# A change to a kernel

A Trainium2 kernel in Tile. Each change is traced through the code before it is run; then its result is given, and at the end why.

## The inputs

From the reference program:

~~~python
D_MODEL = 1024
BATCH = 1
SEQ = 512
DEPTH = 2
N_MEM = 256
DA_HEADS = 4
DA_HEAD_DIM = 64
DA_V_DIM = 2 * DA_HEAD_DIM
DA_WIDTH = DA_HEADS * DA_V_DIM
LRU_WIDTH = 512
LRU_BLOCKS = 8
LRU_BLOCK = LRU_WIDTH // LRU_BLOCKS
LRU_C = 8.0
CONV_WIDTH = 4
CONV_LEFT = 2
CONV_RIGHT = 1
MIX_WIDTH = DA_WIDTH + LRU_WIDTH
IN_WIDTH = 3 * DA_WIDTH + 2 * LRU_WIDTH
ROPE_THETA = 500000.0
ROPE_DIM = DA_HEAD_DIM // 4
X_HEADS = 4
X_HEAD_DIM = D_MODEL // X_HEADS
D_FF = 4 * D_MODEL
Q_BLOCK = 128
EPS = 1e-6
kernel_name = "hybrid_diffattn_rglru_memory_encoder"
_drawn_inputs = setup_inputs
def setup_inputs(seed: int = 0) -> dict:
    key = jax.random.key(seed)
    ks = iter(jax.random.split(key, 64))
    f32 = jnp.float32
    def nrm(shape, scale):
        return jax.random.normal(next(ks), shape, f32) * scale
    def gain(shape):
        return 1.0 + 0.02 * jax.random.normal(next(ks), shape, f32)
    u = jax.random.uniform(next(ks), (DEPTH, 2, LRU_WIDTH), f32, 0.9, 0.999)
    a0 = u ** (1.0 / LRU_C)
    lru_a_param = jnp.log(a0) - jnp.log1p(-a0)
    offs = jax.random.randint(next(ks), (BATCH, 1), 0, 1024, dtype=jnp.int32)
    positions = jnp.arange(SEQ, dtype=jnp.int32)[None, :] + offs
    return {
        "x": nrm((BATCH, SEQ, D_MODEL), 1.0),
        "mem": nrm((BATCH, N_MEM, D_MODEL), 1.0),
        "positions": positions,
        "g_mix": gain((DEPTH, D_MODEL)),
        "w_in": nrm((DEPTH, D_MODEL, IN_WIDTH), D_MODEL ** -0.5),
        "da_lq1": nrm((DEPTH, DA_HEAD_DIM), 0.1),
        "da_lk1": nrm((DEPTH, DA_HEAD_DIM), 0.1),
        "da_lq2": nrm((DEPTH, DA_HEAD_DIM), 0.1),
        "da_lk2": nrm((DEPTH, DA_HEAD_DIM), 0.1),
        "da_subln_g": gain((DEPTH, DA_V_DIM)),
        "lru_conv_w": nrm((DEPTH, CONV_WIDTH, LRU_WIDTH), CONV_WIDTH ** -0.5),
        "lru_conv_b": nrm((DEPTH, LRU_WIDTH), 0.01),
        "lru_w_r": nrm((DEPTH, 2, LRU_BLOCKS, LRU_BLOCK, LRU_BLOCK), LRU_BLOCK ** -0.5),
        "lru_b_r": nrm((DEPTH, 2, LRU_BLOCKS, LRU_BLOCK), 0.01),
        "lru_w_i": nrm((DEPTH, 2, LRU_BLOCKS, LRU_BLOCK, LRU_BLOCK), LRU_BLOCK ** -0.5),
        "lru_b_i": nrm((DEPTH, 2, LRU_BLOCKS, LRU_BLOCK), 0.01),
        "lru_a_param": lru_a_param,
        "lru_norm_g": gain((DEPTH, LRU_WIDTH)),
        "w_out": nrm((DEPTH, MIX_WIDTH, D_MODEL), MIX_WIDTH ** -0.5),
        "g_xq": gain((DEPTH, D_MODEL)),
        "g_mem": gain((DEPTH, D_MODEL)),
        "xa_wq": nrm((DEPTH, D_MODEL, D_MODEL), D_MODEL ** -0.5),
        "xa_wk": nrm((DEPTH, D_MODEL, D_MODEL), D_MODEL ** -0.5),
        "xa_wv": nrm((DEPTH, D_MODEL, D_MODEL), D_MODEL ** -0.5),
        "xa_wo": nrm((DEPTH, D_MODEL, D_MODEL), D_MODEL ** -0.5),
        "g_mlp": gain((DEPTH, D_MODEL)),
        "mlp_w1": nrm((DEPTH, D_MODEL, D_FF), D_MODEL ** -0.5),
        "mlp_w2": nrm((DEPTH, D_FF, D_MODEL), D_FF ** -0.5),
        "g_final": gain((D_MODEL,)),
    }
def setup_inputs(seed=0):
    import zlib
    import numpy as np
    out = dict(_drawn_inputs(seed))
    spreads = {}
    factors = {'da_lq2': 8.0,
     'da_subln_g': 4.642,
     'lru_b_r': 8.0,
     'lru_b_i': 8.0,
     'lru_norm_g': 4.228,
     'g_xq': 8.0,
     'g_mem': 8.0,
     'g_mlp': 2.695,
     'g_final': 2.751}
    for name, (base, spread) in spreads.items():
        noise = np.random.default_rng([zlib.crc32(name.encode()), seed]).standard_normal(out[name].shape)
        drawn = base * np.exp(spread * noise) if base else spread * noise
        out[name] = __import__('jax').numpy.asarray(drawn.astype(out[name].dtype))
    for name, factor in factors.items():
        out[name] = (out[name] * factor).astype(out[name].dtype)
    return out
~~~

## The kernel

This version passes the check below. Parts that the changes do not touch are left out, as marked.

~~~python
# ... lines 1 to 10 stand in the diff
AF = mybir.ActivationFunctionType
ALU = mybir.AluOpType
AX = mybir.AxisListType
P = 128
S = 512
D = 1024
KD = D // P
NMEM = 256
DEPTH = 2
EPS = 1e-6
T_FM = 0
# ... lines 22 to 29 left out
T_G = 124
NT = 126
# ... lines 32 to 37 stand in the diff
               ("conv_b", 4), ("b_r", 8), ("b_i", 8), ("norm_g", 4), ("subln", 1),
               ("lq", 2), ("lk", 2)):
# ... lines 40 to 43 left out
P_A = P_FINAL + 8
NPAR = P_A + DEPTH * 8
# ... lines 46 to 48 left out
def _parts(v, n, bits=12):
    out = []
    for _ in range(n):
        e = math.floor(math.log2(abs(v))) - (bits - 1)
        p = round(v / 2.0 ** e) * 2.0 ** e
# ... lines 54 to 96 stand in the diff
    def split_scaled(dst_hi, dst_lo, src, sc):
        A.activation(dst_hi, src, AF.Copy, scale=sc)
# ... lines 99 to 149 stand in the diff
            self.acc, self.last, self.n = None, None, 0
        def add(self, ch, n=S):
            sq = T()
            A.activation(sq[:, :n], ch, AF.Square)
            if self.last is not None:
                if self.acc is None:
                    self.acc = self.last
                else:
                    V.tensor_tensor(self.acc[:, :n], self.acc[:, :n], self.last[:, :n], op=ALU.add)
# ... lines 159 to 176 stand in the diff
        hi, lo = R(), R()
        split_scaled(hi, lo, x[c], pc(l, gname, c))
        nrm.add(x[c])
# ... lines 180 to 187 stand in the diff
            V.tensor_scalar_mul(ang[:, :, f], pf, INV_FREQ[f])
        MAGIC = 12582912.0
# ... lines 190 to 212 left out
        V.tensor_tensor(k0, k0, tmp, op=ALU.add)
        V.tensor_scalar_mul(tmp, tmp, -1.0)
        for kk, s in ((k0, pi2[1]), (k1, c11 * pi2[2]), (k2, c22 * pi2[3]), (k0, pi2[2]),
                      (k1, c11 * pi2[3]), (k0, pi2[3])):
# ... lines 217 to 232 stand in the diff
            V.tensor_tensor(Cv[:, :, j, 0:8], cs, rb8, op=ALU.mult)
            V.tensor_copy(Cv[:, :, j, 8:16], Cv[:, :, j, 0:8])
            V.tensor_copy(Cv[:, :, j, 16:64], rb48)
            V.tensor_tensor(Sv[:, :, j, 8:16], sn, rb8, op=ALU.mult)
            V.tensor_scalar_mul(Sv[:, :, j, 0:8], Sv[:, :, j, 8:16], -1.0)
# ... lines 238 to 255 stand in the diff
        V.tensor_tensor(e, z, z, op=ALU.mult)
        V.tensor_scalar_mul(q, e, 1.0 / 17.0)
        for k in (15, 13, 11, 9, 7, 5, 3):
            V.scalar_tensor_tensor(q, q, 1.0 / k, e, op0=ALU.add, op1=ALU.mult)
# ... lines 260 to 267 stand in the diff
    SHUF = [(i + 8 if i < 8 else i - 8) if i < 16 else i for i in range(32)]
    def v_products(l, xget):
        pms = [MM(), MM(), MM(), AT()]
        for t in range(4):
            hi, lo = weight(l, T_V + t)
            for k2 in range(2):
                k = 2 * t + k2
                xh, xl = xget(k)
                wh = hi[:, k2 * S:(k2 + 1) * S]
# ... lines 277 to 285 stand in the diff
        for c in range(4):
            hi, lo = R(), R()
            split_scaled(hi, lo, pms[c], rt[:, c:c + 1])
            out.append((hi, lo))
        return out
# ... lines 291 to 297 stand in the diff
        cc = T()
        A.activation(cc, xb[:, 0:S], AF.Identity, scale=pc(l, "conv_w", c), bias=pc(l, "conv_b", c))
# ... lines 300 to 302 left out
        ch, cl = R(), R()
        split(ch, cl, cc)
        return cc, ch, cl
    def lru_pair(l, pr, conv, neg, posi):
        gh, gl = weight(l, T_G + pr)
        gs = {}
        for c2 in range(2):
            c = 2 * pr + c2
            cc, ch, cl = conv[c]
            for d in range(2):
# ... lines 313 to 323 stand in the diff
                yield
        av = {}
        for c2 in range(2):
            for d in range(2):
# ... lines 328 to 335 stand in the diff
        yield
        ys = []
        for c2 in range(2):
# ... lines 339 to 345 stand in the diff
                else:
                    V.tensor_tensor_scan(t[:, ::-1], a[:, ::-1], u[:, ::-1], 0.0,
                                         op0=ALU.mult, op1=ALU.add)
# ... lines 349 to 352 left out
    def lru_gelu(l, c, xs, rb, y):
        pm = MM()
# ... lines 355 to 361 stand in the diff
        for y in ys:
            nrm.add(y)
# ... lines 364 to 371 left out
    def qk_one(l, t, xs, Cr, Sr, scale):
        pm = MM()
# ... lines 374 to 376 left out
        V.tensor_tensor(q, pm, Cr, op=ALU.mult)
        G.tensor_tensor(sh, sh, Sr, op=ALU.mult)
        V.tensor_tensor(q, q, sh, op=ALU.add)
        hi, lo = R(), R()
        if scale is None:
            split(hi, lo, q)
        else:
            A.activation(hi, q, AF.Copy, scale=scale)
# ... lines 385 to 391 stand in the diff
        dm(out=b(m0[64:128, :]), in_=b(ql[0:64, :]))
        dm(out=b(m1[0:64, :]), in_=b(ql[64:128, :]))
        dm(out=b(m1[64:128, :]), in_=b(qh[64:128, :]))
        yield
        kh, kl = qk_one(l, T_FM + 2 * h + 1, xs, Cr, Sr, None)
        s0, s1 = R(), R()
        dm(out=b(s0[0:64, :]), in_=b(kh[0:64, :]))
        dm(out=b(s0[64:128, :]), in_=b(kh[0:64, :]))
        dm(out=b(s1[0:64, :]), in_=b(kh[64:128, :]))
# ... lines 401 to 455 stand in the diff
            h = self.h
            pth, ptl = self.pt.pop(half)
            oo = self.o[:, half * 256:(half + 1) * 256]
# ... lines 459 to 476 stand in the diff
            y = rsqrt_small(ms, 4, "dn")
            V.tensor_tensor(y, y, r1, op=ALU.mult)
# ... lines 479 to 488 left out
    def residual_fm(l, t, xs, c, order=range(KD)):
        pm = MM()
        gemm_fm(l, t, xs, pm, order)
        V.tensor_tensor(x[c], x[c], pm, op=ALU.add)
# ... lines 493 to 502 stand in the diff
        if not mem_st:
            nrm = Norm()
# ... lines 505 to 515 stand in the diff
        ms = []
        for k2 in range(4):
            hi, lo = R(), R()
# ... lines 519 to 524 left out
        for h in range(4):
            pm = MM()
# ... lines 527 to 537 left out
        pms = [[MM(), MM()], [MM(), AT()]]
        for k in range(8):
            hi, lo = weight(l, T_VX + k)
            mh, ml = ms[k]
            for c in range(2):
# ... lines 543 to 551 stand in the diff
        for c in range(2):
# ... lines 553 to 560 left out
    def x_q(l, h, xs, rb, out):
        for i in range(2):
            pm = MM()
# ... lines 564 to 567 left out
            split(hi, lo, t)
            out.append((hi, lo))
            yield
# ... lines 571 to 577 stand in the diff
            sc = AT()
            for qq in range(2):
                qc = 2 * half + qq
                o = sc[:, qq * 256:(qq + 1) * 256]
                for i in range(2):
# ... lines 583 to 597 stand in the diff
                V.tensor_scalar_mul(e[:, qq * 256:(qq + 1) * 256], e[:, qq * 256:(qq + 1) * 256], su[:, qq:qq + 1])
            self.e[half] = e
# ... lines 600 to 611 stand in the diff
            for i in range(2):
                pm = AT()
                for m in range(2):
# ... lines 615 to 623 stand in the diff
            return out
    def mlp1(l, bk, xs, rb):
        hid = []
        for i in range(8):
            pm = MM()
# ... lines 629 to 654 left out
    for l in range(DEPTH):
        cat = [None] * 8
        heads = {}
        pms = v_products(l, first_x if l == 0 else (lambda k: xs[k]))
        rt, rb = finish_norm(nrm)
# ... lines 660 to 664 left out
        Cr, Sr = rope_tables(sn, cs, rt)
        nlam, gsub = lam_col(l)
        conv += [lru_conv(l, c, xs, rb) for c in range(1, 4)]
        heads[0] = drain(qk_head(l, 0, xs, Cr, Sr))
        ys = drain(lru_pair(l, 0, conv, neg, posi))
        heads[1] = drain(qk_head(l, 1, xs, Cr, Sr))
        ys += drain(lru_pair(l, 1, conv, neg, posi))
# ... lines 672 to 682 left out
        def fill(n=1):
# ... lines 684 to 720 left out
        rt, rb = finish_norm(nrm)
        ox = []
        qs = []
        drain(x_q(l, 0, xs, rb, qs))
# ... lines 725 to 741 left out
        rt, rb = finish_norm(nrm)
        hid = mlp1(l, 0, xs, rb)
        for bk in range(4):
# ... lines 745 to 748 left out
            for m in range(8):
                residual_fm(l, T_W2 + 8 * bk + m, hid, m)
                if bk == 3:
                    if l + 1 < DEPTH:
                        xs[m] = prep_x(l + 1, "g_mix", m, nrm)
                    else:
                        nrm.add(x[m])
            hid = nxt
    rt, rb = finish_norm(nrm)
# ... lines 758 to 764 stand in the diff
def _layout(i):
    f = {n: np.asarray(v) for n, v in i.items()}
# ... lines 767 to 773 left out
    tiles = []
    for l in range(DEPTH):
        wi = f["w_in"][l]
        q, k, v, xb, gb = (wi[:, 512 * j:512 * (j + 1)] for j in range(5))
# ... lines 778 to 784 left out
    W = np.concatenate(tiles, 0)
    def cols(v):
        return v.reshape(-1, P).T
    par = np.zeros((P, NPAR), np.float32)
    for l in range(DEPTH):
# ... lines 790 to 804 left out
        par[:, P_A + 8 * l:P_A + 8 * l + 8] = cols(f["lru_a_param"][l])
# ... lines 806 to 812 stand in the diff
    }
# ... lines 814 to 825 left out
~~~

## The check

Each version is built for the chip and then run in the instruction-level simulator with its race detector on. The run must end, and the outputs must be finite and agree with the reference within bounds. A version can fail by a data race, a semaphore race, a deadlock, NaN or inf, wrong values, a read of memory that it has not written, or a refusal by the build. The simulator fills memory that was never written with NaN and refuses most reads of bytes that still belong to an earlier tile. Tile gives a tile its slot at its first write; tiles of one tag take their slots in the order in which the code first writes them, while other ready work may be reordered; a deadlock over slots is found when the kernel is built. The race detector takes semaphore waits and drains, with what follows from them, as order. Queue order serves between TensorE's matmuls and transposes, except in the row-tile case below; on another engine it does not order a compute instruction's write after an earlier compute instruction's read, whatever the distance. It also counts as data races, when nothing orders them, two engines on one PSUM bank and 32-partition quadrant, reads included; two matmuls from different row tiles of one tiling mode into one bank and quadrant; and two Pool instructions in which different Q7 cores both read or both write the same 16 partitions, the cores being counted from each operand's start partition. A wait on an engine's compute instruction covers its earlier compute instructions. Most reads of SBUF or PSUM bytes last written under another tensor's name are refused, padding included.

## Change 1, to the kernel above

~~~diff
--- before.py
+++ after.py
@@ -1,10 +1,11 @@
+import bisect
+import heapq
 import math
-from contextlib import ExitStack
+from contextlib import ExitStack, contextmanager
 import numpy as np
 import concourse.bass as bass
 import concourse.tile as tile
 from concourse import mybir
-from concourse.masks import make_identity
 F32 = mybir.dt.float32
 F32R = mybir.dt.float32r
 I32 = mybir.dt.int32
@@ -32,6 +33,9 @@
 NRAW = 3
 NR = 50
 NTMP = 15
+NSM = 40
+SPLIT_AHEAD = 8.0
+LOAD_AHEAD = 20.0
 PC = {}
 _o = 0
 for _n, _w in (("g_mix", 8), ("g_xq", 8), ("g_mem", 8), ("g_mlp", 8), ("conv_w", 16),
@@ -54,43 +58,297 @@
         out.append(p)
         v -= p
     return out
+class _View:
+    def __init__(self, root, chain=(), box=None, shape=None, plain=True):
+        self.root, self.chain, self.plain = root, chain, plain
+        self.shape = list(shape)
+        self.box = box
+    def __getitem__(self, key):
+        if not isinstance(key, tuple):
+            key = (key,)
+        box, shape = list(self.box), []
+        for d, n in enumerate(self.shape):
+            k = key[d] if d < len(key) else slice(None)
+            if isinstance(k, int):
+                a, z = k, k + 1
+            else:
+                a, z, st = k.indices(n)
+                if st < 0:
+                    a, z = z + 1, a + 1
+                shape.append(z - a)
+            if self.plain and d < 2:
+                box[2 * d], box[2 * d + 1] = self.box[2 * d] + a, self.box[2 * d] + z
+        plain = self.plain and all(not isinstance(k, int) for k in key)
+        return _View(self.root, self.chain + (("__getitem__", (key,), {}),), box, shape, plain)
+    def _then(self, name, *a, shape=None, plain=False, **k):
+        return _View(self.root, self.chain + ((name, a, k),), self.box, shape or self.shape, plain)
+    def bitcast(self, dt):
+        return self._then("bitcast", dt, plain=self.plain)
+    def unsqueeze(self, d):
+        return self._then("unsqueeze", d, shape=self.shape[:d] + [1] + self.shape[d:])
+    def to_broadcast(self, shape):
+        return self._then("to_broadcast", shape, shape=list(shape))
+    def split_free(self, *dims):
+        names = [f"d{i}" for i in range(len(dims))]
+        return self._then("rearrange", f"p ({' '.join(names)}) -> p {' '.join(names)}",
+                          shape=[self.shape[0], *dims], **dict(zip(names[:-1], dims)))
+    def real(self):
+        v = self.root.tile
+        for name, a, k in self.chain:
+            v = getattr(v, name)(*a, **k)
+        return v
+class _Root:
+    def __init__(self, tag, shape, dtype, name):
+        self.tag, self.shape, self.dtype, self.name = tag, list(shape), dtype, name
+        self.log, self.left, self.tile, self.slot, self.end = [], 0, None, None, 0.0
+class _Op:
+    __slots__ = ("eng", "calls", "dur", "key", "idx", "npred", "succ", "ready", "roots", "new",
+                 "table", "start", "end", "bytes", "preds")
+class _Engine:
+    def __init__(self, plan, name):
+        self.plan, self.name = plan, name
+    def __getattr__(self, method):
+        return lambda *a, **k: self.plan.record(self.name, method, a, k)
+class Plan:
+    LAT = 0.2
+    LOOK = 0.15
+    TABLE = 1.283
+    SETS = {"Exp": "exp", "Tanh": "exp", "Sigmoid": "sig", "Sqrt": "sqrt",
+            "Gelu_apprx_tanh": "gelu", "Sin": "sin"}
+    def __init__(self, nc, tags):
+        self.nc, self.tags = nc, tags
+        self.ops, self.roots, self.cur = [], [], None
+        self.t = 0.0
+        self.lead = 0.0
+        self.run = [None, [], []]
+        self.engines = {"pe": nc.tensor, "dve": nc.vector, "act": nc.scalar, "pool": nc.gpsimd, "sp": nc.sync}
+    def engine(self, name):
+        return _Engine(self, name)
+    def tile(self, tag, shape, dtype):
+        r = _Root(tag, shape, dtype, f"{tag}_{len(self.roots)}")
+        self.roots.append(r)
+        return _View(r, (), [0, shape[0], 0, shape[1]], shape)
+    @contextmanager
+    def group(self):
+        self.cur = "open"
+        yield
+        self.cur = None
+    @contextmanager
+    def ahead(self, us):
+        old, self.lead = self.lead, us
+        yield
+        self.lead = old
+    def cost(self, eng, m, a, k):
+        out = a[0] if a else k["out"]
+        n = 1
+        for d in out.shape[1:]:
+            n *= d
+        if eng == "pe":
+            if m == "transpose":
+                return 0.115
+            f32 = a[1].root.dtype == F32
+            return 0.21 if n < 64 else n * (0.00168 if f32 else 0.000422)
+        if eng == "act":
+            t = 0.093 + n * 0.000833
+            t += 0.093 * sum(isinstance(k.get(x), _View) for x in ("scale", "bias", "accum_out"))
+            return t
+        if eng == "dve":
+            if m == "tensor_tensor_scan":
+                return 1.12
+            if m == "tensor_scalar_mul":
+                return 0.06 + n * 0.00055
+            return 0.067 + n * 0.00105
+        if eng == "pool":
+            return 0.1 + n * (0.0022 if m != "memset" else 0.001)
+        return 0.06
+    def record(self, eng, m, a, k):
+        allv = [v for v in (*a, *k.values()) if isinstance(v, _View)]
+        out = [v for v in (a[0] if a else k["out"], k.get("accum_out")) if isinstance(v, _View)]
+        op = self.cur
+        if not isinstance(op, _Op):
+            op = _Op()
+            op.eng, op.calls, op.dur, op.idx = eng, [], 0.0, len(self.ops)
+            op.succ, op.roots, op.new, op.ready, op.preds = {}, [], [], 0.0, set()
+            op.table, op.bytes = None, 0
+            op.key = self.t - self.lead
+            self.ops.append(op)
+            if self.cur == "open":
+                self.cur = op
+        assert op.eng == eng
+        op.calls.append((m, a, k))
+        c = self.cost(eng, m, a, k)
+        op.dur += c
+        if eng == "pe":
+            self.t += c
+        if m == "dma_start":
+            v = out[0] if out else k["in_"]
+            op.bytes = 4
+            for d in v.shape:
+                op.bytes *= d
+        if m == "activation":
+            op.table = self.SETS.get(str(a[2]).split(".")[-1])
+            if op.table:
+                if op.table != self.run[0]:
+                    self.run = [op.table, [], self.run[1]]
+                op.preds.update(self.run[2])
+                self.run[1].append(op)
+        for v in allv:
+            w = any(v is o for o in out)
+            r, b = v.root, v.box
+            if r not in op.roots:
+                op.roots.append(r)
+                r.left += 1
+                if not r.log:
+                    op.new.append(r)
+            for o, ob, ow in r.log:
+                if o is not op and (w or ow) and b[0] < ob[1] and ob[0] < b[1] and b[2] < ob[3] and ob[2] < b[3]:
+                    op.preds.add(o)
+            if w and b[0] <= 0 and b[2] <= 0 and b[1] >= r.shape[0] and b[3] >= r.shape[1]:
+                r.log = [e for e in r.log if e[0] is op]
+            r.log.append((op, b, w))
+    def schedule(self):
+        ops = self.ops
+        for op in ops:
+            op.preds.discard(op)
+            op.npred = len(op.preds)
+            for p in op.preds:
+                p.succ[op] = None
+        slots = {t: [0.0] * n for t, (_, n, _) in self.tags.items()}
+        waiting = {t: [] for t in self.tags}
+        for op in ops:
+            for r in op.new:
+                if r.tag in slots:
+                    heapq.heappush(waiting[r.tag], (op.key, op.idx))
+        placed = set()
+        free_at = {e: 0.0 for e in self.engines}
+        cand = {e: [] for e in self.engines}
+        bus, table = 0.0, None
+        for op in ops:
+            if op.npred == 0:
+                bisect.insort(cand[op.eng], (op.key, op.idx))
+        order, left = [], len(ops)
+        choice = {}
+        def look(e):
+            best, smin, tries = [], 1e18, 0
+            for key, idx in cand[e]:
+                op = ops[idx]
+                st = max(free_at[e], op.ready)
+                ok = True
+                need = {}
+                for r in op.new:
+                    if r.tag in slots:
+                        need[r.tag] = need.get(r.tag, 0) + 1
+                for tag, n in need.items():
+                    fr = sorted(slots[tag])[:n]
+                    st = max(st, fr[-1])
+                    w = waiting[tag]
+                    while w and w[0][1] in placed:
+                        heapq.heappop(w)
+                    if st >= 1e17:
+                        ok = False
+                    elif w and w[0][1] != idx:
+                        spare = sum(s < 1e17 for s in slots[tag]) - n
+                        if spare < self.tags[tag][2]:
+                            ok = False
+                tries += 1
+                if ok:
+                    if op.table and op.table != table:
+                        pass
+                    best.append((st, key, idx))
+                    smin = min(smin, st)
+                if tries >= 60 and best:
+                    break
+            if not best:
+                return None
+            lim = smin + self.LOOK
+            return min(((k, i, s) for s, k, i in best if s <= lim))
+        dirty = set(self.engines)
+        while left:
+            for e in dirty:
+                choice[e] = look(e)
+            dirty = set()
+            pick = min(((c[2], e) for e, c in choice.items() if c), default=None)
+            if pick is None:
+                raise RuntimeError("no instruction can be placed: " + str(
+                    {t: sum(s < 1e17 for s in v) for t, v in slots.items()}))
+            e = pick[1]
+            key, idx, st = choice[e]
+            op = ops[idx]
+            cand[e].remove((key, idx))
+            dur = op.dur
+            if op.table and op.table != table:
+                dur += self.TABLE
+                table = op.table
+            op.start = st
+            if op.bytes:
+                free_at[e] = st + dur
+                bus = max(bus, st) + op.bytes / 330e3
+                op.end = bus + 1.8
+            else:
+                free_at[e] = op.end = st + dur
+            order.append(op)
+            left -= 1
+            dirty.add(e)
+            for r in op.new:
+                placed.add(idx)
+                if r.tag in slots:
+                    s = slots[r.tag]
+                    j = min(range(len(s)), key=s.__getitem__)
+                    s[j], r.slot = 1e18, j
+            for r in op.roots:
+                r.left -= 1
+                r.end = max(r.end, op.end + self.LAT)
+                if r.left == 0 and r.tag in slots:
+                    slots[r.tag][r.slot] = r.end
+                    dirty.update(self.engines)
+            if op.new:
+                dirty.update(self.engines)
+            for s in op.succ:
+                s.npred -= 1
+                s.ready = max(s.ready, op.end + (self.LAT if s.eng != e else 0.06))
+                if s.npred == 0:
+                    bisect.insort(cand[s.eng], (s.key, s.idx))
+                    dirty.add(s.eng)
+        self.makespan = max(o.end for o in ops)
+        return order
+    def emit(self, tc, order):
+      with tc.manual_schedule():
+        for op in order:
+            for r in op.roots:
+                if r.tile is None:
+                    pool, n, _ = self.tags[r.tag] if r.tag in self.tags else (self.tags["cst"][0], 1, 0)
+                    r.tile = pool.tile(list(r.shape), r.dtype, tag=r.tag if r.tag in self.tags else r.name,
+                                       bufs=n, name=r.name)
+            for m, a, k in op.calls:
+                a = [v.real() if isinstance(v, _View) else v for v in a]
+                k = {n: v.real() if isinstance(v, _View) else v for n, v in k.items()}
+                getattr(self.engines[op.eng], m)(*a, **k)
 def trunk(tc, ctx, xT, memT, pos, W, par, outT):
     nc = tc.nc
-    V, A, G, PE = nc.vector, nc.scalar, nc.gpsimd, nc.tensor
     cst = ctx.enter_context(tc.tile_pool(name="cst", bufs=1))
-    sm = ctx.enter_context(tc.tile_pool(name="sm", bufs=4))
-    rp = ctx.enter_context(tc.tile_pool(name="rp", bufs=NR))
-    wp = ctx.enter_context(tc.tile_pool(name="wp", bufs=3))
-    tp = ctx.enter_context(tc.tile_pool(name="tp", bufs=NTMP))
-    pp = ctx.enter_context(tc.tile_pool(name="pp", bufs=4))
-    ps = ctx.enter_context(tc.tile_pool(name="ps", bufs=2, space=bass.MemoryType.PSUM))
-    cnt = [0]
-    def nm(s):
-        cnt[0] += 1
-        return f"{s}_{cnt[0]}"
-    def R(shape=(P, S)):
-        return rp.tile(list(shape), F32R, tag="r", name=nm("r"))
+    sb = ctx.enter_context(tc.tile_pool(name="sb", bufs=1))
+    ps = ctx.enter_context(tc.tile_pool(name="ps", bufs=1, space=bass.MemoryType.PSUM))
+    plan = Plan(nc, {
+        "cst": (cst, 1, 0),
+        "r": (sb, NR, 2), "t": (sb, NTMP, 2), "xb": (sb, 2, 1), "rb": (sb, 1, 0), "Cr": (sb, 1, 0), "Sr": (sb, 1, 0),
+        "wraw": (sb, NRAW, 1), "whi": (sb, 2, 1), "wlo": (sb, 2, 1), "pt": (sb, 4, 1), "s": (sb, NSM, 4),
+        "mm": (ps, 3, 1), "at": (ps, 5, 1),
+    })
+    V, A, G, PE, SP = (plan.engine(e) for e in ("dve", "act", "pool", "pe", "sp"))
+    def C(shape, dt, name):
+        return plan.tile("c_" + name, shape, dt)
+    def R():
+        return plan.tile("r", [P, S], F32R)
     def T():
-        return tp.tile([P, S], F32, tag="t", bufs=NTMP, name=nm("t"))
-    def SM(n, tag=None, bufs=4, dt=F32):
-        return sm.tile([P, n], dt, tag=tag or f"s{n}", bufs=bufs, name=nm("s"))
+        return plan.tile("t", [P, S], F32)
+    def SM(n):
+        return plan.tile("s", [P, n], F32)
     def MM():
-        return ps.tile([P, S], F32, tag="mm", bufs=3, name=nm("mm"))
+        return plan.tile("mm", [P, S], F32)
     def AT():
-        return ps.tile([P, S], F32, tag="at", bufs=5, name=nm("at"))
-    def b(ap):
-        return ap.bitcast(F32)
-    SETS = {AF.Exp: "exp", AF.Tanh: "exp", AF.Sigmoid: "sig", AF.Sqrt: "sqrt",
-            AF.Gelu_apprx_tanh: "gelu", AF.Sin: "sin"}
-    runs = [None, [], []]
-    def act(out, in_, func, **kw):
-        i = A.activation(out, in_, func, **kw).ins
-        if SETS[func] != runs[0]:
-            runs[:] = [SETS[func], [], runs[1]]
-        for name in runs[2]:
-            tc.add_manual_dep(i, name, mybir.DependencyInfo(
-                mybir.DependencyClass.NoSync, mybir.DependencyReason.DATA), reason="function sets")
-        runs[1].append(i.name)
+        return plan.tile("at", [P, S], F32)
+    def b(v):
+        return v.bitcast(F32)
     def split(dst_hi, dst_lo, src):
         A.activation(dst_hi, src, AF.Copy)
         V.tensor_tensor(dst_lo, src, b(dst_hi), op=ALU.subtract)
@@ -99,51 +357,57 @@
         V.scalar_tensor_tensor(dst_lo, src, sc, b(dst_hi), op0=ALU.mult, op1=ALU.subtract)
     pre = {}
     def raw_weight(l, t):
-        raw = wp.tile([P, 1024], F32, tag="wraw", bufs=NRAW, name=nm("wraw"))
-        nc.sync.dma_start(out=raw, in_=W[l * NT + t])
+        raw = plan.tile("wraw", [P, 1024], F32)
+        with plan.ahead(LOAD_AHEAD):
+            SP.dma_start(out=raw, in_=W[l * NT + t])
         return raw
     def weight(l, t):
         raw = pre.pop(t, None) if l == 0 else None
         if raw is None:
             raw = raw_weight(l, t)
-        hi = wp.tile([P, 1024], F32R, tag="whi", bufs=2, name=nm("whi"))
-        lo = wp.tile([P, 1024], F32R, tag="wlo", bufs=2, name=nm("wlo"))
-        split(hi, lo, raw)
+        hi = plan.tile("whi", [P, 1024], F32R)
+        lo = plan.tile("wlo", [P, 1024], F32R)
+        with plan.ahead(SPLIT_AHEAD):
+            split(hi, lo, raw)
         return hi, lo
     def gemm_fm(l, t, xs, out, order=range(KD)):
         hi, lo = weight(l, t)
         for i, k in enumerate(order):
             xh, xl = xs[k]
             wh = hi[:, k * P:(k + 1) * P]
-            PE.matmul(out, wh, xh, start=(i == 0), stop=False)
-            PE.matmul(out, wh, xl, start=False, stop=False)
-            PE.matmul(out, lo[:, k * P:(k + 1) * P], xh, start=False, stop=(i == KD - 1))
+            with plan.group():
+                PE.matmul(out, wh, xh, start=(i == 0), stop=False)
+                PE.matmul(out, wh, xl, start=False, stop=False)
+                PE.matmul(out, lo[:, k * P:(k + 1) * P], xh, start=False, stop=(i == KD - 1))
     def rsqrt_small(ms, n, tag):
-        y = SM(n, tag=tag + "y", bufs=4)
+        y = SM(n)
         V.tensor_scalar(y.bitcast(I32), ms.bitcast(I32), -0.5, 1597463007.0,
                         op0=ALU.mult, op1=ALU.add)
         for _ in range(3):
-            t = SM(n, tag=tag + "t", bufs=2)
+            t = SM(n)
             V.tensor_tensor(t, y, y, op=ALU.mult)
             V.scalar_tensor_tensor(t, t, -0.5, ms, op0=ALU.mult, op1=ALU.mult)
             V.scalar_tensor_tensor(y, t, 1.5, y, op0=ALU.add, op1=ALU.mult)
         return y
     def bcast(col, ncol, out):
-        for c in range(ncol):
+        with plan.group():
+          for c in range(ncol):
             PE.transpose(out[:, c * P:(c + 1) * P], col[:, c:c + 1].to_broadcast([P, P]), ident)
-    x = [cst.tile([P, S], F32, name=f"x{c}") for c in range(KD)]
-    prm = cst.tile([P, NPAR], F32, name="prm")
-    G.dma_start(out=prm, in_=par)
-    post = cst.tile([P, 4], I32, name="post")
-    G.dma_start(out=post, in_=pos)
+    x = [C([P, S], F32, f"x{c}") for c in range(KD)]
+    prm = C([P, NPAR], F32, "prm")
+    SP.dma_start(out=prm, in_=par)
+    post = C([P, 4], I32, "post")
+    SP.dma_start(out=post, in_=pos)
     def load_x(c):
-        nc.sync.dma_start(out=x[c], in_=xT[c * P:(c + 1) * P, :])
+        SP.dma_start(out=x[c], in_=xT[c * P:(c + 1) * P, :])
     def pc(l, name, i):
         o = l * NPL + PC[name] + i
         return prm[:, o:o + 1]
-    ident = cst.tile([P, P], F32, name="ident")
-    make_identity(nc, ident)
-    ones = cst.tile([P, P], F32, name="ones")
+    ident = C([P, P], F32, "ident")
+    G.memset(ident, 0.0)
+    G.affine_select(out=ident, in_=ident, compare_op=ALU.not_equal, fill=1.0, base=0,
+                    pattern=[[-1, P]], channel_multiplier=1)
+    ones = C([P, P], F32, "ones")
     G.memset(ones, 1.0)
     class Norm:
         def __init__(self):
@@ -159,18 +423,19 @@
             self.last = sq
         def rstd(self, width, ncol, tag):
             st = AT()
-            for c in range(ncol):
-                cs = slice(c * P, (c + 1) * P)
-                PE.matmul(st[:, c:c + 1], self.acc[:, cs], ones[:, 0:1], start=True, stop=False)
-                PE.matmul(st[:, c:c + 1], self.last[:, cs], ones[:, 0:1], start=False, stop=True)
-            ms = SM(ncol, tag=tag + "m", bufs=2)
+            with plan.group():
+                for c in range(ncol):
+                    cs = slice(c * P, (c + 1) * P)
+                    PE.matmul(st[:, c:c + 1], self.acc[:, cs], ones[:, 0:1], start=True, stop=False)
+                    PE.matmul(st[:, c:c + 1], self.last[:, cs], ones[:, 0:1], start=False, stop=True)
+            ms = SM(ncol)
             V.tensor_scalar(ms, st[:, :ncol], 1.0 / width, EPS, op0=ALU.mult, op1=ALU.add)
             return rsqrt_small(ms, ncol, tag)
     def finish_norm(nrm):
         rt = nrm.rstd(D, 4, "nx")
         bp = AT()
         bcast(rt, 4, bp)
-        rb = tp.tile([P, S], F32, tag="rb", bufs=1, name=nm("rb"))
+        rb = plan.tile("rb", [P, S], F32)
         A.activation(rb, bp, AF.Copy)
         return rt, rb
     def prep_x(l, gname, c, nrm):
@@ -180,8 +445,8 @@
         return hi, lo
     def rope_angles():
         def t(name):
-            return cst.tile([P, 4, 8], F32, name=name)
-        pf = cst.tile([P, 4], F32, name="posf")
+            return C([P, 4, 8], F32, name)
+        pf = C([P, 4], F32, "posf")
         V.tensor_copy(pf, post)
         ang = t("ang")
         for f in range(8):
@@ -217,16 +482,16 @@
             fma(r, kk, -s, r)
         V.tensor_scalar(r, r, 3.1415925, -3.1415925, op0=ALU.min, op1=ALU.max)
         sn, hf, cs = t("rsin"), t("rhalf"), t("rcos")
-        act(sn, r, AF.Sin)
-        act(hf, r, AF.Sin, scale=0.5)
+        A.activation(sn, r, AF.Sin)
+        A.activation(hf, r, AF.Sin, scale=0.5)
         V.tensor_tensor(cs, hf, hf, op=ALU.mult)
         V.tensor_scalar(cs, cs, -2.0, 1.0, op0=ALU.mult, op1=ALU.add)
         return sn, cs
     def rope_tables(sn, cs, rt):
         Ct, St = T(), T()
         G.memset(St, 0.0)
-        Cv = Ct.rearrange("p (c j d) -> p c j d", c=4, j=2)
-        Sv = St.rearrange("p (c j d) -> p c j d", c=4, j=2)
+        Cv = Ct.split_free(4, 2, 64)
+        Sv = St.split_free(4, 2, 64)
         rb8 = rt.unsqueeze(2).to_broadcast([P, 4, 8])
         rb48 = rt.unsqueeze(2).to_broadcast([P, 4, 48])
         for j in range(2):
@@ -238,18 +503,19 @@
         out = []
         for src, tag in ((Ct, "Cr"), (St, "Sr")):
             p_ = AT()
-            for c in range(4):
-                PE.transpose(p_[:, c * P:(c + 1) * P], src[:, c * P:(c + 1) * P], ident)
-            dst = tp.tile([P, S], F32, tag=tag, bufs=1, name=nm(tag))
+            with plan.group():
+                for c in range(4):
+                    PE.transpose(p_[:, c * P:(c + 1) * P], src[:, c * P:(c + 1) * P], ident)
+            dst = plan.tile(tag, [P, S], F32)
             A.activation(dst, p_, AF.Copy)
             out.append(dst)
         return out
     def decay_scales():
         n = DEPTH * 8
         ap = prm[:, P_A:P_A + n]
-        e, d, z, q, m = (cst.tile([P, n], F32, name=f"dec{i}") for i in range(5))
+        e, d, z, q, m = (C([P, n], F32, f"dec{i}") for i in range(5))
         A.activation(e, ap, AF.Abs)
-        act(e, e, AF.Exp, scale=-1.0)
+        A.activation(e, e, AF.Exp, scale=-1.0)
         V.tensor_scalar(d, e, 2.0, None, op0=ALU.add)
         V.reciprocal(d, d)
         V.tensor_tensor(z, e, d, op=ALU.mult)
@@ -260,8 +526,8 @@
         V.scalar_tensor_tensor(q, q, 1.0, z, op0=ALU.add, op1=ALU.mult)
         V.tensor_scalar(m, ap, -1.0, 0.0, op0=ALU.mult, op1=ALU.max)
         V.scalar_tensor_tensor(q, q, 2.0, m, op0=ALU.mult, op1=ALU.add)
-        neg = cst.tile([P, n], F32, name="dneg")
-        posi = cst.tile([P, n], F32, name="dpos")
+        neg = C([P, n], F32, "dneg")
+        posi = C([P, n], F32, "dpos")
         V.tensor_scalar_mul(neg, q, -8.0)
         V.tensor_scalar_mul(posi, q, 8.0)
         return neg, posi
@@ -277,9 +543,10 @@
                 wl = lo[:, k2 * S:(k2 + 1) * S]
                 for c in range(4):
                     a_ = xh[:, c * P:(c + 1) * P]
-                    PE.matmul(pms[c], a_, wh, start=(k == 0), stop=False)
-                    PE.matmul(pms[c], a_, wl, start=False, stop=False)
-                    PE.matmul(pms[c], xl[:, c * P:(c + 1) * P], wh, start=False, stop=(k == 7))
+                    with plan.group():
+                        PE.matmul(pms[c], a_, wh, start=(k == 0), stop=False)
+                        PE.matmul(pms[c], a_, wl, start=False, stop=False)
+                        PE.matmul(pms[c], xl[:, c * P:(c + 1) * P], wh, start=False, stop=(k == 7))
         return pms
     def v_finish(pms, rt):
         out = []
@@ -291,7 +558,7 @@
     def lru_conv(l, c, xs, rb):
         pm = MM()
         gemm_fm(l, T_FM + 8 + c, xs, pm)
-        xb = tp.tile([P, S + 4], F32, tag="xb", bufs=2, name=nm("xb"))
+        xb = plan.tile("xb", [P, S + 4], F32)
         G.memset(xb[:, 0:2], 0.0)
         G.memset(xb[:, S + 2:S + 4], 0.0)
         V.tensor_tensor(xb[:, 2:S + 2], pm, rb, op=ALU.mult)
@@ -313,11 +580,12 @@
                 for q in range(2):
                     pm = MM()
                     o = (4 * c2 + 2 * d + q) * P
-                    PE.matmul(pm, gh[:, o:o + P], ch, start=True, stop=False)
-                    PE.matmul(pm, gh[:, o:o + P], cl, start=False, stop=False)
-                    PE.matmul(pm, gl[:, o:o + P], ch, start=False, stop=True)
+                    with plan.group():
+                        PE.matmul(pm, gh[:, o:o + P], ch, start=True, stop=False)
+                        PE.matmul(pm, gh[:, o:o + P], cl, start=False, stop=False)
+                        PE.matmul(pm, gl[:, o:o + P], ch, start=False, stop=True)
                     t = T()
-                    act(t, pm, AF.Sigmoid, bias=pc(l, "b_i" if q else "b_r", d * 4 + c))
+                    A.activation(t, pm, AF.Sigmoid, bias=pc(l, "b_i" if q else "b_r", d * 4 + c))
                     if q:
                         G.tensor_tensor(t, cc, t, op=ALU.mult)
                     gs[c2, d, q] = t
@@ -328,8 +596,8 @@
                 r = gs[c2, d, 0]
                 col = l * 8 + d * 4 + 2 * pr + c2
                 a, a2 = T(), T()
-                act(a, r, AF.Exp, scale=neg[:, col:col + 1])
-                act(r, r, AF.Tanh, scale=posi[:, col:col + 1])
+                A.activation(a, r, AF.Exp, scale=neg[:, col:col + 1])
+                A.activation(r, r, AF.Tanh, scale=posi[:, col:col + 1])
                 A.activation(a2, a, AF.Square)
                 V.scalar_tensor_tensor(r, a2, 1.0, r, op0=ALU.add, op1=ALU.mult)
                 av[c2, d] = a
@@ -339,7 +607,7 @@
             res = []
             for d in range(2):
                 u, t, a = gs[c2, d, 1], gs[c2, d, 0], av[c2, d]
-                act(t, t, AF.Sqrt)
+                A.activation(t, t, AF.Sqrt)
                 V.tensor_tensor(u, u, t, op=ALU.mult)
                 if d == 0:
                     V.tensor_tensor_scan(t, a, u, 0.0, op0=ALU.mult, op1=ALU.add)
@@ -355,7 +623,7 @@
         gemm_fm(l, T_FM + 12 + c, xs, pm)
         t = T()
         V.tensor_tensor(t, pm, rb, op=ALU.mult)
-        act(t, t, AF.Gelu_apprx_tanh)
+        A.activation(t, t, AF.Gelu_apprx_tanh)
         V.tensor_tensor(y, y, t, op=ALU.mult)
     def lru_norm(l, ys, cat):
         nrm = Norm()
@@ -385,7 +653,7 @@
             V.scalar_tensor_tensor(lo, q, scale, b(hi), op0=ALU.mult, op1=ALU.subtract)
         return hi, lo
     def qk_head(l, h, xs, Cr, Sr):
-        dm = G.dma_start
+        dm = SP.dma_start
         qh, ql = qk_one(l, T_FM + 2 * h, xs, Cr, Sr, 0.125)
         m0, m1 = R(), R()
         dm(out=b(m0[0:64, :]), in_=b(qh[0:64, :]))
@@ -401,55 +669,58 @@
         dm(out=b(s1[64:128, :]), in_=b(kh[64:128, :]))
         return m0, m1, s0, s1, kl
     def lam_col(l):
-        pr = SM(2, tag="lamp")
+        pr = SM(2)
         V.tensor_tensor(pr, prm[:, l * NPL + PC["lq"]:l * NPL + PC["lq"] + 2],
                         prm[:, l * NPL + PC["lk"]:l * NPL + PC["lk"] + 2], op=ALU.mult)
         st = AT()
         PE.matmul(st[:, 0:2], ones, pr, start=True, stop=True)
-        e = SM(2, tag="lame")
-        act(e, st[:, 0:2], AF.Exp)
+        e = SM(2)
+        A.activation(e, st[:, 0:2], AF.Exp)
         li = 0.8 - 0.6 * float(np.exp(-0.3 * l))
-        nl = cst.tile([P, 1], F32, name=f"nlam{l}")
+        nl = C([P, 1], F32, f"nlam{l}")
         V.scalar_tensor_tensor(nl, e[:, 1:2], -li, e[:, 0:1], op0=ALU.add, op1=ALU.subtract)
-        g = cst.tile([P, 1], F32, name=f"sublng{l}")
+        g = C([P, 1], F32, f"sublng{l}")
         V.tensor_scalar_mul(g, pc(l, "subln", 0), 1.0 - li)
         return nl, g
     class Head:
         def __init__(self, h, ops, vt, nlam, gsub):
             self.h, self.ops, self.vt, self.nlam, self.gsub = h, ops, vt, nlam, gsub
-            self.sums = SM(8, tag="dsum", bufs=3)
+            self.r1 = SM(4)
             self.pr, self.pt, self.o = {}, {}, None
         def scores(self, qc):
             m0, m1, s0, s1, kl = self.ops
-            sums = self.sums
+            sums = SM(2)
             es = []
             for j in range(2):
                 m_, s_ = (m0, s0) if j == 0 else (m1, s1)
                 sc = AT()
                 mq = m_[:, qc * P:(qc + 1) * P]
-                PE.matmul(sc, mq, s_, start=True, stop=False)
-                PE.matmul(sc, m_[64 * j:64 * j + 64, qc * P:(qc + 1) * P],
-                          kl[64 * j:64 * j + 64, :], start=False, stop=True)
-                nmx = SM(1, tag="nmx", bufs=6)
+                with plan.group():
+                    PE.matmul(sc, mq, s_, start=True, stop=False)
+                    PE.matmul(sc, m_[64 * j:64 * j + 64, qc * P:(qc + 1) * P],
+                              kl[64 * j:64 * j + 64, :], start=False, stop=True)
+                nmx = SM(1)
                 V.tensor_reduce(nmx, sc, axis=AX.X, op=ALU.max, negate=True)
                 e = T()
-                act(e, sc, AF.Exp, bias=nmx, accum_out=sums[:, 2 * qc + j:2 * qc + j + 1])
+                A.activation(e, sc, AF.Exp, bias=nmx, accum_out=sums[:, j:j + 1])
                 es.append(e)
-            rc = SM(1, tag="drc", bufs=6)
-            V.reciprocal(rc, sums[:, 2 * qc + 1:2 * qc + 2])
-            V.scalar_tensor_tensor(rc, rc, sums[:, 2 * qc:2 * qc + 1], self.nlam, op0=ALU.mult, op1=ALU.mult)
+            rc = SM(1)
+            V.reciprocal(rc, sums[:, 1:2])
+            V.scalar_tensor_tensor(rc, rc, sums[:, 0:1], self.nlam, op0=ALU.mult, op1=ALU.mult)
             V.scalar_tensor_tensor(es[0], es[1], rc, es[0], op0=ALU.mult, op1=ALU.add)
+            V.reciprocal(self.r1[:, qc:qc + 1], sums[:, 0:1])
             self.pr[qc] = es[0]
         def turn(self, qc):
             half, qq = divmod(qc, 2)
             if qq == 0:
-                self.pt[half] = [pp.tile([P, 2, 4, P], F32R, tag="pt", bufs=4, name=nm("pt")) for _ in range(2)]
+                self.pt[half] = [plan.tile("pt", [P, 2, 4, P], F32R) for _ in range(2)]
             pth, ptl = self.pt[half]
             pr = self.pr.pop(qc)
             tr = AT()
-            for kc in range(4):
-                PE.transpose(tr[:, kc * P:(kc + 1) * P], pr[:, kc * P:(kc + 1) * P], ident)
-            split(pth[:, qq], ptl[:, qq], tr.rearrange("p (k q) -> p k q", k=4))
+            with plan.group():
+                for kc in range(4):
+                    PE.transpose(tr[:, kc * P:(kc + 1) * P], pr[:, kc * P:(kc + 1) * P], ident)
+            split(pth[:, qq], ptl[:, qq], tr.split_free(4, P))
         def pv(self, half):
             if self.o is None:
                 self.o = AT()
@@ -459,18 +730,19 @@
             for kc in range(4):
                 vh, vl = self.vt[kc]
                 vh_, vl_ = vh[:, h * P:(h + 1) * P], vl[:, h * P:(h + 1) * P]
-                PE.matmul(oo, vh_, pth[:, :, kc, :], start=(kc == 0), stop=False)
-                PE.matmul(oo, vh_, ptl[:, :, kc, :], start=False, stop=False)
-                PE.matmul(oo, vl_, pth[:, :, kc, :], start=False, stop=(kc == 3))
+                with plan.group():
+                    PE.matmul(oo, vh_, pth[:, :, kc, :], start=(kc == 0), stop=False)
+                    PE.matmul(oo, vh_, ptl[:, :, kc, :], start=False, stop=False)
+                    PE.matmul(oo, vl_, pth[:, :, kc, :], start=False, stop=(kc == 3))
         def norm(self):
-            r1 = SM(4, tag="dr1", bufs=2)
-            V.reciprocal(r1, self.sums.rearrange("p (q j) -> p q j", j=2)[:, :, 0])
+            r1 = self.r1
             sq = T()
             A.activation(sq, self.o, AF.Square)
             st = AT()
-            for c in range(4):
-                PE.matmul(st[:, c:c + 1], sq[:, c * P:(c + 1) * P], ones[:, 0:1], start=True, stop=True)
-            ms = SM(4, tag="dms", bufs=2)
+            with plan.group():
+                for c in range(4):
+                    PE.matmul(st[:, c:c + 1], sq[:, c * P:(c + 1) * P], ones[:, 0:1], start=True, stop=True)
+            ms = SM(4)
             V.tensor_tensor(ms, st[:, 0:4], r1, op=ALU.mult)
             V.scalar_tensor_tensor(ms, ms, 1.0 / P, r1, op0=ALU.mult, op1=ALU.mult)
             V.tensor_scalar(ms, ms, EPS, None, op0=ALU.add)
@@ -493,10 +765,11 @@
     def mem_load():
         out = []
         for i in range(2):
-            m = wp.tile([P, 4, 256], F32, tag="wraw", bufs=NRAW, name=nm("mem"))
-            nc.sync.dma_start(out=m, in_=memT[:, 4 * i:4 * i + 4, :])
+            m = plan.tile("wraw", [P, 1024], F32)
+            with plan.ahead(LOAD_AHEAD):
+                SP.dma_start(out=m, in_=memT[:, 1024 * i:1024 * (i + 1)])
             out.append(m)
-        return [out[k // 4][:, k % 4, :] for k in range(8)]
+        return [out[k // 4][:, 256 * (k % 4):256 * (k % 4 + 1)] for k in range(8)]
     mem_st = []
     def mem_kv(l, res):
         mc = mem_load()
@@ -505,11 +778,11 @@
             for k in range(8):
                 nrm.add(mc[k], 256)
             rt = nrm.rstd(D, 2, "nm")
-            rtk = cst.tile([P, 2], F32, name="rstdm")
+            rtk = C([P, 2], F32, "rstdm")
             V.tensor_copy(rtk, rt)
             bp = AT()
             bcast(rt, 2, bp)
-            rb = cst.tile([P, 256], F32, name="rstdmb")
+            rb = C([P, 256], F32, "rstdmb")
             A.activation(rb, bp[:, :256], AF.Copy)
             mem_st.extend([rtk, rb])
         rtk, rb = mem_st
@@ -543,9 +816,10 @@
                 for n in range(2):
                     wh, wl = hi[:, n * S:(n + 1) * S], lo[:, n * S:(n + 1) * S]
                     a_ = mh[:, c * P:(c + 1) * P]
-                    PE.matmul(pms[c][n], a_, wh, start=(k == 0), stop=False)
-                    PE.matmul(pms[c][n], a_, wl, start=False, stop=False)
-                    PE.matmul(pms[c][n], ml[:, c * P:(c + 1) * P], wh, start=False, stop=(k == 7))
+                    with plan.group():
+                        PE.matmul(pms[c][n], a_, wh, start=(k == 0), stop=False)
+                        PE.matmul(pms[c][n], a_, wl, start=False, stop=False)
+                        PE.matmul(pms[c][n], ml[:, c * P:(c + 1) * P], wh, start=False, stop=(k == 7))
             if k < 7:
                 yield
         vx = []
@@ -571,7 +845,7 @@
     class XHead:
         def __init__(self, h, q, kx, vx):
             self.h, self.q, self.kx, self.vx = h, q, kx, vx
-            self.pt = [pp.tile([P, 2, S], F32R, tag="pt", bufs=4, name=nm("xpt")) for _ in range(2)]
+            self.pt = [plan.tile("pt", [P, 2, S], F32R) for _ in range(2)]
             self.e = {}
         def scores(self, half):
             kh, kl = self.kx[self.h]
@@ -583,15 +857,16 @@
                     qh, ql = self.q[i]
                     qh, ql = qh[:, qc * P:(qc + 1) * P], ql[:, qc * P:(qc + 1) * P]
                     k_h, k_l = kh[:, i * 256:(i + 1) * 256], kl[:, i * 256:(i + 1) * 256]
-                    PE.matmul(o, qh, k_h, start=(i == 0), stop=False)
-                    PE.matmul(o, qh, k_l, start=False, stop=False)
-                    PE.matmul(o, ql, k_h, start=False, stop=(i == 1))
-            nmx = SM(2, tag="xnm", bufs=3)
-            V.tensor_reduce(nmx, sc.rearrange("p (q k) -> p q k", q=2), axis=AX.X, op=ALU.max, negate=True)
+                    with plan.group():
+                        PE.matmul(o, qh, k_h, start=(i == 0), stop=False)
+                        PE.matmul(o, qh, k_l, start=False, stop=False)
+                        PE.matmul(o, ql, k_h, start=False, stop=(i == 1))
+            nmx = SM(2)
+            V.tensor_reduce(nmx, sc.split_free(2, 256), axis=AX.X, op=ALU.max, negate=True)
             e = T()
-            su = SM(2, tag="xsu", bufs=3)
+            su = SM(2)
             for qq in range(2):
-                act(e[:, qq * 256:(qq + 1) * 256], sc[:, qq * 256:(qq + 1) * 256], AF.Exp,
+                A.activation(e[:, qq * 256:(qq + 1) * 256], sc[:, qq * 256:(qq + 1) * 256], AF.Exp,
                              bias=nmx[:, qq:qq + 1], accum_out=su[:, qq:qq + 1])
             V.reciprocal(su, su)
             for qq in range(2):
@@ -600,12 +875,13 @@
         def turn(self, half):
             e = self.e.pop(half)
             tr = AT()
-            for qq in range(2):
+            with plan.group():
+              for qq in range(2):
                 for m in range(2):
                     PE.transpose(tr[:, m * 256 + qq * P:m * 256 + (qq + 1) * P],
                                  e[:, qq * 256 + m * P:qq * 256 + (m + 1) * P], ident)
             hs = slice(half * 256, (half + 1) * 256)
-            split(self.pt[0][:, :, hs], self.pt[1][:, :, hs], tr.rearrange("p (m q) -> p m q", m=2))
+            split(self.pt[0][:, :, hs], self.pt[1][:, :, hs], tr.split_free(2, 256))
         def pv(self):
             pth, ptl = self.pt
             out = []
@@ -615,9 +891,10 @@
                     col = self.h * 256 + i * P
                     vh, vl = self.vx[m][col // S]
                     vh, vl = vh[:, col % S:col % S + P], vl[:, col % S:col % S + P]
-                    PE.matmul(pm, vh, pth[:, m], start=(m == 0), stop=False)
-                    PE.matmul(pm, vh, ptl[:, m], start=False, stop=False)
-                    PE.matmul(pm, vl, pth[:, m], start=False, stop=(m == 1))
+                    with plan.group():
+                        PE.matmul(pm, vh, pth[:, m], start=(m == 0), stop=False)
+                        PE.matmul(pm, vh, ptl[:, m], start=False, stop=False)
+                        PE.matmul(pm, vl, pth[:, m], start=False, stop=(m == 1))
                 hi, lo = R(), R()
                 split(hi, lo, pm)
                 out.append((hi, lo))
@@ -758,7 +1035,9 @@
     for c in range(KD):
         o = T()
         V.scalar_tensor_tensor(o, x[c], prm[:, P_FINAL + c:P_FINAL + c + 1], rb, op0=ALU.mult, op1=ALU.mult)
-        nc.sync.dma_start(out=outT[c * P:(c + 1) * P, :], in_=o)
+        SP.dma_start(out=outT[c * P:(c + 1) * P, :], in_=o)
+    order = plan.schedule()
+    plan.emit(tc, order)
 def _fm(w):
     k, m = w.shape
     return w.reshape(k // P, P, m // P, P).transpose(2, 1, 0, 3).reshape(m // P, P, -1)
@@ -806,7 +1085,7 @@
     par[:, P_FINAL:P_FINAL + 8] = cols(f["g_final"])
     return {
         "in_xT": f["x"].reshape(S, D).T,
-        "in_memT": f["mem"].reshape(NMEM, KD, P).transpose(2, 1, 0),
+        "in_memT": f["mem"].reshape(NMEM, KD, P).transpose(2, 1, 0).reshape(P, KD * NMEM),
         "in_pos": f["positions"].reshape(4, P).T,
         "in_W": W,
         "in_par": par,
~~~

### Trace

**Step 1. The diff, hunk by hunk.**
- Imports: `make_identity` goes; `bisect`, `heapq` and `contextmanager` come. New constants `NSM=40`, `SPLIT_AHEAD=8.0`, `LOAD_AHEAD=20.0`.
- `_View`, `_Root`, `_Op`, `Plan`: instructions are recorded with footprint boxes, list-scheduled, then emitted under `tc.manual_schedule()`.
- Pools: tags r 50, t 15, xb 2, rb/Cr/Sr 1, wraw 3, whi/wlo 2, pt 4, s 40; PSUM mm 3, at 5.
- `act` goes; its set ordering moves into `record`.
- Weights: loads and splits get earlier keys. GEMM triples become groups.
- `prm`, `post` and the qk copies move to SP. `ident` is built by memset plus `affine_select`.
- `rstd`, `bcast`, rope transposes and turns become one group each.
- `Head`: `r1` is filled per column; `sums` becomes `[P,2]` per qc.
- `mem_load`: flat `[P,1024]` tiles, and the host layout matches.
- XHead scores and `pv`: one group per triple.
- Output DMA through SP; `schedule`, then `emit`.

**Step 2. Views.** For `a[:, ::-1]`, `indices(512)` gives (511, -1, -1), and the code turns this into 0..512. `pth[:, qq]` on `[P,2,4,P]` gets box columns qq..qq+1; `pth[:, :, kc, :]` gets 0..2. `split_free` sets `plain=False`, so the box stays that of the whole source. `ang[:, :, f]` claims all of 0..4 and prunes the log, but `op.preds.add(o)` comes before the pruning, so each partial write is chained to the one before it. Boxes are conservative in bytes.

**Step 3. Emission and slots.** Is a tile ever emitted while all slots of its tag are live? A new root sets `s[j] = 1e18`, and the slot is freed only when `r.left == 0`, after its last user is in the order. The emitted order therefore never holds more than n tiles of a tag. Each new root's first op is a write: `e` and `sums` in the Exp, `nmx` in the reduce, `r1` in the reciprocal. If no choice remains, `RuntimeError` is raised at build; whether that occurs depends on left-out code. Predecessors always have lower indices, so there is no data cycle.

**Step 4. Space.** PSUM: 3 + 5 = 8 banks, as before. Large SBUF tags keep their counts: 50, 15, 2, 3, 2, 2, 4. Small tiles: `SM(4)` is 16 bytes, padded to 32, times 40 = 1280 bytes. The printed old tags alone (nx and nm y/t/m, dn y/t, lamp, lame, dsum, nmx, drc, dr1, dms, xnm, xsu) exceed 40 buffers of 32 bytes. The total shrinks.

**Step 5. New operands.** The `affine_select` fills 1.0 where p - j is zero and otherwise keeps the zeros: identity. Both instructions are on Pool, and the in-place read matches the previous output partition for partition. SP copies use the same dtype on both sides, so there is no cast and HWDGE serves. The host reshape puts element (p, k, n) at 256k+n, and `out[k // 4][:, 256 * (k % 4):...]` reads it. `r1[:, qc]` is 1/sums[:,0], the same quantity as the old strided reciprocal; four qc fill four columns before `norm`.

**Step 6. Tables.** `op.preds.update(self.run[2])` makes each run follow the previous one. Copy and Square have no set. Nothing is lost with `act`.

**Step 7. Does the planner keep accumulation groups in one bank apart?** The Trainium skill on PSUM says that a `first_mm` matmul clears the written bits over the whole 2 KiB bank on its quadrants, and that a second open group's start makes the first group's next matmul overwrite. The planner orders two of PE's ops only on overlapping boxes: `b[2] < ob[3] and ob[2] < b[3]`. It has no bank term.
- `rstd`: the column pairs are inside one `plan.group()`, hence atomic.
- A GEMM into a whole tile, gates, `v_products`, mem V: one group per bank.
- `Head.pv`: halves 0..256 and 256..512 share `self.o`. Half 0's kc1 is ready 0.06 after kc0, inside `LOOK = 0.15`, and has the lower key. Half 1 stays behind unless `vt` is late; `vt` comes early. It closes in practice, not by an edge.
- XHead `scores`: continued below.

**Step 8. XHead scores by hand.** One `sc = AT()` holds qq=0 in columns 0..256 and qq=1 in 256..512. The groups are:
- a: qq0 i0, start
- b: qq0 i1, no start
- c: qq1 i0, start
- d: qq1 i1

Edges: a to b through the box, c to d; none from b to c. Inputs: a and c need `q[0]`, b and d need `q[1]`. `x_q` makes `q[0]` and `q[1]` from separate 24-matmul GEMMs, each about 24 × 0.216 = 5.2 µs on the planner's clock. So `q[0]` is split while `q[1]`'s GEMM runs. When that GEMM ends, `q[1]` still needs a DVE multiply (about 0.6), an ACT copy (about 0.5), a DVE subtract (about 0.6) and latencies: about 2.5 µs.

In `look`, b is absent or starts about 2.5 µs later; c starts at `free_at`. With `lim = smin + 0.15` b is excluded, and the order becomes a, c, b, d if no lower-keyed PE work is ready. The same applies when PE stalls in a preceding head's turn.

**Step 9. Effect of a, c, b.** a writes columns 0..256 and sets bits. c's start clears bits on all 512 columns and sets those of 256..512. b's first matmul, start=False, finds bits clear in 0..256 and overwrites, so a's contribution (half the 256-wide head dimension) is lost. Its later two accumulate. On a chip the values are finite and wrong, feed a softmax with gains of 8, and reach x. `manual_schedule` receives this order as program order, and TensorE's queue keeps it; no race arises.

**Step 10. Does the call order allow it?** The visible line is `drain(x_q(l, 0, xs, rb, qs))` before the loop, so `q[1]` of head 0 is the last GEMM before the interleaving. The lines that call `scores` and the next `x_q` are left out. If the next head's GEMM is recorded first, its 5 µs covers the gap for head 0. With several heads and two layers, some stall in which `q[0]` is ready and `q[1]` is not remains likely.

**Step 11. Weighing.** Space, operands, tile order and first writes close. The open fault is the missing bank edge in XHead scores, reached in a likely but unproven schedule. A build failure over slots is the lesser risk. The forecast is wrong values, with moderate confidence.

Verdict before the run: it gives wrong values (chance of passing: 45 in 100).

### Result

The version deadlocked.

~~~text
DeadlockException: Deadlock detected!
Tile xb_116_107 (needed by I-108, InstMemset from kernel.py::325) is waiting for a slot of tag 'xb' of pool 'sb' (bufs=2); all of that tag's slots are held by xb_108_104, xb_72_99.
Tile wraw_105_251 (needed by I-252, InstDMACopy from kernel.py::325) is waiting for a slot of tag 'wraw' of pool 'sb' (bufs=3); all of that tag's slots are held by wraw_14_72, wraw_43_127, wraw_69_137.
If the tiles on a line above must be live at the same time, raise bufs= for their tag or give some of them another tag.
  line 1101, in kernel: with tile.TileContext(nc) as tc, ExitStack() as ctx:
~~~

## Trying a fix

The first line says that Pool's memset I-108 opens `xb_116` while `xb_72` and `xb_108` hold both slots. `lru_conv` opens `xb` with two memsets, on columns 0:2 and 514:516. `record` puts the root in `op.new` of the first only, and their boxes do not overlap, so no edge joins them. `schedule` tests slots only for `op.new`: the second memset may go first, unchecked, and `emit` creates the tile there. Step 3 missed this. On the second line SP's I-252 waits for `wraw_105`; likely a consequence, through work queued behind Pool. A repair can put a root's first operation before all its others; done in `record`, it also covers `pt`, `r1`, XHead's `e` and `sc`. The same box test lacks step 7's bank edge; PSUM roots get whole-bank boxes.

~~~diff
--- before.py
+++ after.py
@@ -196,9 +196,13 @@
             w = any(v is o for o in out)
             r, b = v.root, v.box
+            if r.tag in ("mm", "at"):
+                b = [0, r.shape[0], 0, r.shape[1]]
             if r not in op.roots:
                 op.roots.append(r)
                 r.left += 1
                 if not r.log:
+                    r.first = op
                     op.new.append(r)
+                op.preds.add(r.first)
             for o, ob, ow in r.log:
                 if o is not op and (w or ow) and b[0] < ob[1] and ob[0] < b[1] and b[2] < ob[3] and ob[2] < b[3]:
~~~

Every operation on a root now follows the one that passed the slot test, so no tile is emitted without a counted slot, and whole-bank boxes keep XHead's four groups in their recorded order. All new edges run from lower to higher index, so they close no data cycle; tile counts and space stay. The remaining risk is the planner's own `RuntimeError`, or another fault behind this one in the first full run. A pass is somewhat more likely than not. Chance of passing: 64 in 100.

The patched version passed the check.

The run confirms that the two repairs, `r.first` and the whole-bank boxes, together pass the check; the patched version was not run on a chip. No run tested `r.first` without the whole-bank boxes, so step 9's wrong sums remain unshown. The patch cures the slot fault and keeps the planner. Putting the first recorded operation before all others is not the only possible repair: booking the slot at whichever operation is placed first would also count it. It gives up some freedom: the planner places the second DMA into `m0` after the first, and the disjoint column writes of XHead's `sc` keep recorded order.

## Why change 1 failed

A slot booked for one operation protects a tile only if that operation is also the first one emitted on it; an edge drawn from overlapping boxes does not supply that for disjoint writes. Before the change the kernel had no planner of its own: Tile itself gave each tile its slot at its first write, and tiles of one tag were first written in the order of the code.

On a chip. The build stops while the instructions are being ordered, so no program exists and nothing reaches a chip.

The trace in hindsight. Step 3 went wrong. It argued from `s[j] = 1e18` that "The emitted order therefore never holds more than n tiles of a tag". That assumes the op carrying `op.new` is always emitted first. Its list of first writers omitted `xb`, and no step visited the disjoint writes in `lru_conv`. Step 2 stopped at boxes being conservative in bytes, which says nothing about slots. Step 11 repeated the error: it said that tile order and first writes close, and ranked a build failure over slots as the lesser risk.

The overlap test that step 7 quoted for the banks was the one to apply to the memsets as well.

The forecast named the missing bank edge in XHead `scores`. In the failing code no edge joins qq0 i1 to qq1 i0, so the concern has a basis in the code, but whether that order arises was not run. The patched version lacks that gap: `b = [0, r.shape[0], 0, r.shape[1]]` on the `mm` and `at` tiles makes every write to one overlap the others.

To carry over. When a change adds its own scheduler that books a tile's slot at the first recorded op, check that every other op on that tile is ordered after it, by an edge or a chain of edges, or that the slot is booked at whichever op is placed first, especially where the first writes cover disjoint parts.
